# A change to a kernel

A Trainium2 kernel in Tile. Each change is traced through the code before it is run; then its result is given, and at the end why.

## The inputs

From the reference program:

~~~python
D_MODEL = 1024
BATCH = 1
SEQ = 512
DEPTH = 2
GRID_W = 64
CTX_LEN = 256
N_MIXERS = 4
HEAD_DIM = 64
ROPE_BASE = 10000.0
RMS_EPS = 1e-6
D_FF = ((8 * D_MODEL // 3 + 255) // 256) * 256
N_MOD = 6
DA_HEADS = D_MODEL // (2 * HEAD_DIM)
DA_VDIM = 2 * HEAD_DIM
Q_BLOCK = 128
SC_WIDTH = 3
WA_HEADS = D_MODEL // HEAD_DIM
WA_KV_HEADS = 4
WINDOW = 128
W_BLOCK = WINDOW
HG_EXPAND = 128
HG_HEADS = D_MODEL // HG_EXPAND
HG_DK = HG_EXPAND
HG_DV = D_MODEL // HG_HEADS
HG_FDIM = HG_HEADS * HG_DK
CHUNK = 64
kernel_name = 'hybrid_interleaved_diffusion_block'
_drawn_inputs = setup_inputs
def setup_inputs(seed: int = 0) -> dict:
    key = jax.random.key(seed)
    keys = jax.random.split(key, 32)
    counter = [0]
    def nrm(shape, scale):
        k = keys[counter[0]]
        counter[0] += 1
        return jax.random.normal(k, shape, jnp.float32) * scale
    D, F = D_MODEL, D_FF
    nA, nB, nC, nD = n_layers_of(0), n_layers_of(1), n_layers_of(2), n_layers_of(3)
    wa_cols = (WA_HEADS + 2 * WA_KV_HEADS) * HEAD_DIM
    return {
        'x': nrm((BATCH, SEQ, D), 1.0),
        'c': nrm((BATCH, D), 1.0),
        'ctx': nrm((BATCH, CTX_LEN, D), 1.0),
        'c_ctx': nrm((D,), 1.0),
        'ada_w': nrm((DEPTH, D, N_MOD * D), 0.5 * D ** -0.5),
        'ada_b': nrm((DEPTH, N_MOD * D), 0.02),
        'norm1_g': 1.0 + nrm((DEPTH, D), 0.02),
        'norm2_g': 1.0 + nrm((DEPTH, D), 0.02),
        'ffn_w_in': nrm((DEPTH, D, 2 * F), D ** -0.5),
        'ffn_w_out': nrm((DEPTH, F, D), F ** -0.5),
        'final_g': 1.0 + nrm((D,), 0.02),
        'da_wqkv': nrm((nA, D, 3 * D), D ** -0.5),
        'da_lambda': nrm((nA, 4, HEAD_DIM), 0.1),
        'da_subln_g': 1.0 + nrm((nA, DA_VDIM), 0.02),
        'da_wo': nrm((nA, D, D), D ** -0.5),
        'sc_w_in': nrm((nB, D, 3 * D), D ** -0.5),
        'sc_conv_w': nrm((nB, SC_WIDTH, D), SC_WIDTH ** -0.5),
        'sc_w_out': nrm((nB, D, D), D ** -0.5),
        'wa_wqkv': nrm((nC, D, wa_cols), D ** -0.5),
        'wa_sinks': nrm((nC, WA_HEADS), 0.5),
        'wa_wo': nrm((nC, WA_HEADS * HEAD_DIM, D), D ** -0.5),
        'hg_w_in': nrm((nD, D, 5 * D), D ** -0.5),
        'hg_lb': nrm((2, DEPTH, HG_FDIM), 0.1),
        'hg_gnorm_g': 1.0 + nrm((nD, HG_DV), 0.02),
        'hg_wo': nrm((nD, D, D), D ** -0.5),
    }
def setup_inputs(seed=0):
    import zlib
    import numpy as np
    out = dict(_drawn_inputs(seed))
    spreads = {}
    factors = {'norm1_g': 4.739,
     'norm2_g': 6.482,
     'final_g': 2.941,
     'da_lambda': 4.038,
     'da_subln_g': 8.0}
    for name, (base, spread) in spreads.items():
        noise = np.random.default_rng([zlib.crc32(name.encode()), seed]).standard_normal(out[name].shape)
        drawn = base * np.exp(spread * noise) if base else spread * noise
        out[name] = jnp.asarray(drawn.astype(out[name].dtype))
    for name, factor in factors.items():
        out[name] = (out[name] * factor).astype(out[name].dtype)
    return out
~~~

## The kernel

This version passes the check below. Parts that the changes do not touch are left out, as marked.

~~~python
import math
from contextlib import ExitStack
import numpy as np
import concourse.bass as bass
import concourse.tile as tile
from concourse import mybir
from concourse.masks import make_identity
from concourse._compat import with_exitstack
F32 = mybir.dt.float32
F32R = mybir.dt.float32r
AF = mybir.ActivationFunctionType
ALU = mybir.AluOpType
AX = mybir.AxisListType
PSUM = bass.MemoryType.PSUM
P = 128
EPS = 1e-6
LAM_INIT = 0.8 - 0.6 * math.exp(-0.3 * 0)
@with_exitstack
def block_kernel(
    es: ExitStack,
    tc: tile.TileContext,
    x, c, ctx, c_ctx, ada_w, ada_b, norm1_g, norm2_g, ffn_w_in, ffn_w_out, final_g,
    da_wqkv, da_lambda, da_subln_g, da_wo, sc_w_in, sc_conv_w, sc_w_out,
    rope_cos, rope_sin, out,
):
    nc = tc.nc
    T = x.shape[1]
    C = ctx.shape[1]
    D = x.shape[2]
    F = ffn_w_out.shape[1]
    DB, FB, TB, CB = D // P, F // P, T // P, C // P
    KV = T + C
    KB = KV // P
    NH = D // P
    HD = 64
    H2 = T // 2
    halves = ((0, H2), (H2, T))
    const = es.enter_context(tc.tile_pool(name="const", bufs=1))
    wp = es.enter_context(tc.tile_pool(name="wp", bufs=3))
    def split(hi, lo, src):
        nc.scalar.copy(hi, src)
        nc.vector.tensor_tensor(lo, src, hi.bitcast(F32), op=ALU.subtract)
    def split_w(raw, w, name):
        hi = wp.tile([P, 1024], F32R, tag="whi", name=f"whi_{name}")
        lo = wp.tile([P, 1024], F32R, tag="wlo", name=f"wlo_{name}")
        split(hi[:, :w], lo[:, :w], raw[:, :w])
        return hi, lo
    def load_w(src, name):
        n, ncol = src.shape[0] // P, src.shape[1]
        w = n * ncol
        raw = wp.tile([P, 1024], F32, tag="raw", name=f"raw_{name}")
        nc.sync.dma_start(
            raw[:, :w].rearrange("p (k c) -> p k c", c=ncol),
            src.rearrange("(k p) c -> p k c", p=P),
        )
        return tuple(
            t[:, :w].rearrange("p (k c) -> p k c", c=ncol) for t in split_w(raw, w, name)
        )
    def mm3(ps, sh, sl, mh, ml, start, stop):
        nc.tensor.matmul(ps, sh, mh, start=start, stop=False)
        nc.tensor.matmul(ps, sh, ml, start=False, stop=False)
        nc.tensor.matmul(ps, sl, mh, start=False, stop=stop)
    def gemm_block(ps, ws, mov):
        n, k = len(mov), 0
        for wh, wl in ws:
            for i in range(wh.shape[1]):
                mm3(ps, wh[:, i, :], wl[:, i, :], mov[k][0], mov[k][1], k == 0, k == n - 1)
                k += 1
    def cut(mov, a, b):
        return [(h[:, a:b], l[:, a:b]) for h, l in mov]
    st1 = const.tile([P, P], F32, name="st1")
    st2 = const.tile([P, P], F32, name="st2")
    nc.vector.memset(st1, 0.0)
    nc.vector.memset(st2, 0.0)
# ... lines 75 to 80 stand in the diff
    nc.vector.memset(ones_f, 1.0)
    ones_r = const.tile([P, P], F32R, name="ones_r")
# ... lines 83 to 133 stand in the diff
        rl = ap.tile([P, 4], F32, tag="rl", name=f"rl{name}")[:, :n]
        nc.vector.tensor_copy(rh, r)
        nc.vector.tensor_tensor(rl, r, rh.bitcast(F32), op=ALU.subtract)
        ps = psB.tile([P, 512], F32, tag=tag, name=f"spr{name}")[:, :n * P]
        for i, q in enumerate((rh.bitcast(F32), rl)):
            dg = ap.tile([P, 4, P], F32R, tag=f"dg{i}", bufs=1, name=f"dg{i}{name}")[:, :n, :]
            nc.gpsimd.tensor_tensor(
                dg, ident[:, None, :].to_broadcast([P, n, P]), q[:, :, None].to_broadcast([P, n, P]),
                op=ALU.mult,
            )
            nc.tensor.matmul(ps, ones_r, dg.rearrange("p a b -> p (a b)"), start=(i == 0), stop=(i == 1))
        return ps
    def nat_rstd(src, tag, name):
        nb = len(src)
        ss = ap.tile([P, 8], F32, tag="ss", name=f"ss{name}")
        for t in range(nb):
# ... lines 150 to 156 stand in the diff
        nc.vector.tensor_scalar(v, v, 1.0 / D, EPS, op0=ALU.mult, op1=ALU.add)
        r = ap.tile([P, 4], F32, tag="sr", name=f"sr{name}")[:, :nb]
        nc.gpsimd.tensor_tensor(r, v, mhalf[:, :nb], op=ALU.pow)
        ps = spread(r, nb, "pt", name)
        o = ap.tile([P, 512], F32, tag=tag, bufs=1, name=f"rs{name}")[:, :nb * P]
        nc.vector.tensor_copy(o, ps)
        return o
    def norm_apply(pool, tag, dst, src, rstd, a, b, n):
        t = pool.tile([P, 512], F32, tag=tag, name="na")[:, :n]
        nc.vector.scalar_tensor_tensor(t, src, a, rstd, op0=ALU.mult, op1=ALU.mult)
        nc.scalar.activation(dst[0], t, AF.Identity, bias=b)
# ... lines 168 to 186 stand in the diff
            for i in range(4):
                kb = 4 * hf + i
                for n, w in enumerate((hi, lo)):
                    nc.tensor.matmul(
                        pm, cst[:, kb, :], w[:, i * 256:(i + 1) * 256],
                        start=(kb == 0 and n == 0), stop=(kb == DB - 1 and n == 1),
                    )
        mr = ap.tile([4, 256], F32, tag="mr", bufs=1, name=f"mr{k}")
        nc.vector.tensor_copy(mr, pm)
        pt = psB.tile([P, 512], F32, tag="pt", name=f"pmt{k}")[:, :8].rearrange("p (s c) -> p s c", c=4)
        for s in range(2):
            nc.tensor.transpose(pt[:, s, :], mr[:, s * P:(s + 1) * P], ident[0:4, 0:4])
        nc.vector.reduce_sum(out=m0[:, k], in_=pt.rearrange("p s (m h) -> p s m h", h=2), axis=AX.X)
        nc.vector.tensor_tensor(
# ... lines 201 to 258 stand in the diff
        nc.vector.tensor_tensor(lamr[:, 2 * i, :], lamr[:, 2 * i, :], lamr[:, 2 * i + 1, :], op=ALU.mult)
        nc.vector.reduce_sum(out=ld[:, i:i + 1], in_=lamr[:, 2 * i, :], axis=AX.X)
# ... lines 261 to 267 stand in the diff
            nc.sync.dma_start(raw, ada_w[l, k * P:(k + 1) * P, j * D:(j + 1) * D])
            s = sil[:, 0, k:k + 1]
            if k == 0:
# ... lines 271 to 276 stand in the diff
                ps[:, k:k + 1], acc[:, k * P:(k + 1) * P], ones_f[:, 0:1], start=True, stop=True
            )
# ... lines 279 to 284 stand in the diff
        r = ap.tile([P, T], F32, tag="rt", name=f"rt{name}")
        s = ap.tile([P, T], F32, tag="sw", bufs=1, name=f"sw{name}")
        if scale is None:
            nc.scalar.copy(r, ps)
        else:
            nc.scalar.activation(r, ps, AF.Copy, scale=scale)
        nc.vector.stream_shuffle(s, r, SWAP)
        nc.gpsimd.tensor_tensor(r, r, rcos, op=ALU.mult)
        nc.gpsimd.tensor_tensor(s, s, rsin, op=ALU.mult)
        nc.gpsimd.tensor_tensor(r, r, s, op=ALU.add)
        return r
    def halves_to(dst, src, both):
        for m in range(2):
            s = src[64 * m:64 * m + 64]
            for d in range(2):
                o = dst[m][64 * d:64 * d + 64]
                nc.sync.dma_start(
                    o.bitcast(F32), (s if both else s[:, d, :]).bitcast(F32)
                )
    def finish_q(h, ps):
        r = rope(ps, HD ** -0.5, f"q{h}")
        qt = ap.tile([P, 2, T], F32R, tag="qt", bufs=1, name=f"qt{h}")
        split(qt[:, 0, :], qt[:, 1, :], r)
        q = [ap.tile([P, 2, T], F32R, tag=f"qs{m}", name=f"qs{h}_{m}") for m in range(2)]
        halves_to(q, qt, True)
        return q
    def finish_k(h, ps, psc):
        r = rope(ps, None, f"k{h}")
        kt = ap.tile([P, 2, KV], F32R, tag="qt", bufs=1, name=f"kt{h}")
        split(kt[:, 0, T:], kt[:, 1, T:], psc)
        split(kt[:, 0, :T], kt[:, 1, :T], r)
        ks = [ap.tile([P, KV], F32R, tag=f"ks{m}", name=f"ks{h}_{m}") for m in range(2)]
        halves_to(ks, kt, False)
        return ks
    def finish_v(g, t, ps):
        vh = ap.tile([P, 256], F32R, tag=f"vh{t}", name=f"vh{g}_{t}")
# ... lines 321 to 355 stand in the diff
        for pr in range(2):
            pts = []
            for kh in range(2):
                pts.append(
                    (ap.tile([P, 3, 256], F32R, tag="pth", bufs=3, name=f"pth{h}_{pr}_{kh}"),
                     ap.tile([P, 3, 256], F32R, tag="ptl", bufs=3, name=f"ptl{h}_{pr}_{kh}"))
                )
            for s in range(2):
                qb = 2 * pr + s
                e = []
                mx = ap.tile([P, 2], F32, tag="mx", bufs=3, name=f"mx{h}_{qb}")
                for m in range(2):
                    S = psB.tile([P, 1024], F32, tag="S", name=f"S{h}_{qb}_{m}")
                    for a, b in ((0, 512), (512, KV)):
                        for j in range(2):
                            nc.tensor.matmul(
                                S[:, a:b], q[m][:, j, qb * P:(qb + 1) * P], ks[m][:, a:b],
                                start=(j == 0), stop=(j == 1),
                            )
                    nc.vector.tensor_reduce(
                        out=mx[:, m:m + 1], in_=S[:, :KV], axis=AX.X, op=ALU.max, negate=True
                    )
                    em = ap.tile([P, KV], F32, tag="e", bufs=3, name=f"e{h}_{qb}_{m}")
                    nc.scalar.activation(
                        em, S[:, :KV], AF.Exp, bias=mx[:, m:m + 1], accum_out=den[:, m, qb:qb + 1]
                    )
                    e.append(em)
                rr = ap.tile([P, 1], F32, tag="rr", bufs=3, name=f"rr{h}_{qb}")
                nc.vector.reciprocal(rr, den[:, 1, qb:qb + 1])
                nc.vector.scalar_tensor_tensor(
                    rr, rr, nlam, den[:, 0, qb:qb + 1], op0=ALU.mult, op1=ALU.mult
                )
                nc.vector.scalar_tensor_tensor(e[0], e[1], rr, e[0], op0=ALU.mult, op1=ALU.add)
                for kh in range(2):
                    pt = psB.tile([P, 512], F32, tag="pt", name=f"pt{h}_{qb}_{kh}")[:, :3 * P]
                    for i in range(3):
                        k = 3 * kh + i
# ... lines 393 to 398 stand in the diff
                mm3(po, vs[k][0][:, vc], vs[k][1][:, vc], ph[:, k % 3, :], pl[:, k % 3, :], k == 0, k == KB - 1)
            nc.scalar.copy(O[:, pr * 256:(pr + 1) * 256], po)
        sq = ap.tile([P, T], F32, tag="sq", bufs=1, name=f"sq{h}")
        nc.gpsimd.tensor_tensor(sq, O, O, op=ALU.mult)
        ps = psB.tile([P, 512], F32, tag="acc", name=f"pq{h}")[:, :TB]
        for t in range(TB):
            nc.tensor.matmul(
                ps[:, t:t + 1], sq[:, t * P:(t + 1) * P], ones_f[:, 0:1], start=True, stop=True
            )
        v = ap.tile([P, 4], F32, tag="sv", name=f"sv{h}")
        nc.vector.tensor_tensor(v, den[:, 0, :], den[:, 0, :], op=ALU.mult)
        nc.vector.scalar_tensor_tensor(v, v, EPS * P, ps, op0=ALU.mult, op1=ALU.add)
        r = ap.tile([P, 4], F32, tag="sr", name=f"sr{h}")
        nc.gpsimd.tensor_tensor(r, v, mhalf[:, :TB], op=ALU.pow)
# ... lines 413 to 433 stand in the diff
    for k in range(DB):
        nc.sync.dma_start(XT[k], xt_dram[k])
    NA = NH - 2
    onb = tc.alloc_tile_pool(name="onb", bufs=1, side="right", reuse_waits="tile")
    ona = tc.alloc_tile_pool(name="ona", bufs=1, side="right", reuse_waits="tile")
    O = []
# ... lines 440 to 455 stand in the diff
    psC = es.enter_context(tc.tile_pool(name="psC", bufs=8, space=PSUM, reuse_waits="tile"))
    lp = es.enter_context(tc.tile_pool(name="lp", bufs=2, reuse_waits="tile"))
    wob = [load_w(da_wo[0, NA * P:, 512 * i:512 * (i + 1)], f"wob{i}") for i in range(2)]
    def wo_rest(a, b):
        for k in range(DB):
            wh, wl = wob[k // 4]
            cs = slice((k % 4) * P, (k % 4 + 1) * P)
            ps = psC.tile([P, 512], F32, tag="acc", name=f"pob{k}_{a}")[:, :b - a]
            gemm_block(ps, [(wh[:, :, cs], wl[:, :, cs])], cut(O[NA:], a, b))
            residual(ps, k, 0, 2, a, b)
    def norm_half(pool, ps_pool, l, A, jsh, dst, a, b):
        n = b - a
        acc = pool.tile([P, H2], F32, tag="nacc", name="nacc")
        for k in range(DB):
            if k == 0:
                nc.scalar.activation(acc, XT[k][:, a:b], AF.Square)
            else:
                sq = pool.tile([P, H2], F32, tag="nsq", name="nsq")
                nc.scalar.activation(sq, XT[k][:, a:b], AF.Square)
                nc.gpsimd.tensor_tensor(acc, acc, sq, op=ALU.add)
        pn = ps_pool.tile([P, 512], F32, tag="acc", name="pn")[:, :n]
        nc.tensor.matmul(pn, ones_f, acc, start=True, stop=True)
        rs = pool.tile([P, H2], F32, tag="nrs", name="nrs")
        nc.scalar.activation(rs, pn, AF.Sqrt, scale=1.0 / D, bias=EPS)
        nc.vector.reciprocal(rs, rs)
        for k in range(DB):
            norm_apply(
                pool, "na", (dst[k][0][:, a:b], dst[k][1][:, a:b]), XT[k][:, a:b], rs,
                A[:, k:k + 1], mod[l][:, 8 * jsh + k:8 * jsh + k + 1], n,
            )
    def norm_gain(l, gains, jsh):
        A = const.tile([P, DB], F32, name=f"A{l}_{jsh}")
        nc.vector.scalar_tensor_tensor(
            A, mod[l][:, 8 * jsh + 8:8 * jsh + 16], 1.0, gains, op0=ALU.add, op1=ALU.mult
        )
        return A
    def new_h(pool, name):
        return [(pool.tile([P, T], F32R, name=f"{name}h{k}"), pool.tile([P, T], F32R, name=f"{name}l{k}"))
                for k in range(DB)]
    def out_gemm(src, mov, l, j, nlast, ps_pool, name, after):
        nk = len(mov)
        last = []
        for k in range(DB):
            ws = [load_w(src[k0 * P:min(k0 + 8, nk) * P, P * k:P * (k + 1)], f"{name}{k}_{k0}")
                  for k0 in range(0, nk, 8)]
            if k >= DB - nlast:
                last.append((k, ws))
                continue
            ps = ps_pool.tile([P, 512], F32, tag="acc", name=f"po_{name}{k}")
            gemm_block(ps, ws, mov)
            residual(ps, k, l, j, 0, T)
        for a, b in halves:
            for k, ws in last:
                ps = ps_pool.tile([P, 512], F32, tag="acc", name=f"po_{name}{k}_{a}")[:, :b - a]
                gemm_block(ps, ws, cut(mov, a, b))
                residual(ps, k, l, j, a, b)
            after(a, b)
    def ffn_in(l, pool, ps_pool, U, hs, extra):
        for k in range(FB):
            wa = load_w(ffn_w_in[l, :, P * k:P * (k + 1)], f"fa{l}_{k}")
            wb = load_w(ffn_w_in[l, :, F + P * k:F + P * (k + 1)], f"fb{l}_{k}")
            for a, b in halves if k == 0 else ((0, T),):
                n = b - a
                mov = cut(hs, a, b)
                pa = ps_pool.tile([P, 512], F32, tag="acc", name=f"pa{k}")[:, :n]
                gemm_block(pa, [wa], mov)
                pb = ps_pool.tile([P, 512], F32, tag="acc", name=f"pb{k}")[:, :n]
                gemm_block(pb, [wb], mov)
                s = pool.tile([P, 512], F32, tag="t0", name="sl")[:, :n]
                nc.scalar.activation(s, pa, AF.Silu)
# ... lines 526 to 533 stand in the diff
    h2_pool = tc.alloc_tile_pool(name="h2p", bufs=1, side="right", reuse_waits="tile")
    hs = new_h(h2_pool, "h2")
    A = norm_gain(0, n2g[0], 3)
    for a, b in halves:
        wo_rest(a, b)
# ... lines 539 to 545 stand in the diff
    hs = new_h(h1_pool, "h1")
    A = norm_gain(1, n1g[1], 0)
    out_gemm(ffn_w_out[0], U, 0, 5, 1, psC, "fo0_", lambda a, b: norm_half(lp, psC, 1, A, 0, hs, a, b))
    up.release()
    yp = tc.alloc_tile_pool(name="yp", bufs=1, reuse_waits="tile")
    Y = new_h(yp, "y")
    for k in range(DB):
        ws = [(nm, load_w(sc_w_in[0, :, o + P * k:o + P * (k + 1)], f"sc{nm}{k}"))
              for nm, o in (("c", D), ("u", 2 * D), ("b", 0))]
        pss = {nm: psC.tile([P, 512], F32, tag="acc", name=f"ps{nm}{k}") for nm, _ in ws}
        for a, b in halves if k == 0 else ((0, T),):
            for nm, w in ws:
                gemm_block(pss[nm][:, a:b], [w], cut(hs, a, b))
        cg = lp.tile([P, T], F32, tag="t0", name="cg")
        nc.scalar.copy(cg, pss["c"])
        z = lp.tile([P, T], F32, tag="t1", name="z")
        nc.vector.tensor_tensor(z, cg, pss["u"], op=ALU.mult)
        v = lp.tile([P, T], F32, tag="na", name="cv")
        nc.vector.tensor_scalar(v, z, convw[1][:, k:k + 1], None, op0=ALU.mult)
        nc.vector.scalar_tensor_tensor(
            v[:, 1:T], z[:, 0:T - 1], convw[0][:, k:k + 1], v[:, 1:T], op0=ALU.mult, op1=ALU.add
        )
        nc.vector.scalar_tensor_tensor(
            v[:, 0:T - 1], z[:, 1:T], convw[2][:, k:k + 1], v[:, 0:T - 1], op0=ALU.mult, op1=ALU.add
        )
        nc.vector.tensor_tensor(v, v, pss["b"], op=ALU.mult)
        split(Y[k][0], Y[k][1], v)
    h1_pool.release()
    h3_pool = tc.alloc_tile_pool(name="h3p", bufs=1, side="right", reuse_waits="tile")
    hs3 = new_h(h3_pool, "h3")
    A3 = norm_gain(1, n2g[1], 3)
    out_gemm(sc_w_out[0], Y, 1, 2, 2, psC, "so", lambda a, b: norm_half(lp, psC, 1, A3, 3, hs3, a, b))
# ... lines 578 to 584 stand in the diff
    nc.sync.dma_start(gf, final_g[None, :].to_broadcast([P, D]))
    on = [fp.tile([P, D], F32, name=f"on{t}") for t in range(TB)]
    fs = fp.tile([P, TB, 4], F32, name="fs")
    parts = ((0, 4), (4, 7), (7, 8))
    def gather(t, j):
        k0, k1 = parts[j]
        n = (k1 - k0) * P
        pt = psC.tile([P, 512], F32, tag="acc", name=f"ptf{t}_{j}")[:, :n]
        for k in range(k0, k1):
            nc.tensor.transpose(pt[:, (k - k0) * P:(k - k0 + 1) * P], XT[k][:, t * P:(t + 1) * P], ident)
        junk = fp.tile([P, 512], F32, tag="junk", bufs=2, name="fjunk")[:, :n]
        nc.scalar.activation(junk, pt, AF.Square, accum_out=fs[:, t, j:j + 1])
        nc.vector.tensor_tensor(on[t][:, k0 * P:k1 * P], pt, gf[:, k0 * P:k1 * P], op=ALU.mult)
    def finish(a, b):
        ts = range(a // P, b // P)
        for t in ts:
            for j in range(2):
                if a == 0:
                    gather(t, j)
                    gather(t + TB // 2, j)
            gather(t, 2)
        s = fp.tile([P, 2], F32, tag=f"s{a}", name=f"s{a}")
        nc.vector.reduce_sum(out=s, in_=fs[:, a // P:b // P, 0:3], axis=AX.X)
        nc.scalar.activation(s, s, AF.Sqrt, scale=1.0 / D, bias=EPS)
        nc.vector.reciprocal(s, s)
        for i, t in enumerate(ts):
            nc.vector.tensor_scalar(on[t], on[t], s[:, i:i + 1], None, op0=ALU.mult)
            nc.sync.dma_start(out[0, t * P:(t + 1) * P, :], on[t])
    out_gemm(ffn_w_out[1], U, 1, 5, 1, psC, "fo1_", finish)
    up.release()
    fp.release()
    xt_pool.release()
_INS = ['x', 'c', 'ctx', 'c_ctx', 'ada_w', 'ada_b', 'norm1_g', 'norm2_g', 'ffn_w_in', 'ffn_w_out',
        'final_g', 'da_wqkv', 'da_lambda', 'da_subln_g', 'da_wo', 'sc_w_in', 'sc_conv_w', 'sc_w_out']
# ... lines 619 to 629 left out
def kernel(**inputs):
    import concourse.bacc as _bacc
    from concourse.bass_utils import run_bass_kernel_spmd as _run
    nc = _bacc.Bacc("TRN2", target_bir_lowering=False, num_devices=1, dynamic_dma_scratch_size=1024)
    arrays, args = {}, []
    def given(name, a):
        arrays[f"in_{name}_dram"] = a
        args.append(
            nc.dram_tensor(f"in_{name}_dram", a.shape, mybir.dt.from_np(a.dtype), kind="ExternalInput").ap()
# ... lines 639 to 645 left out
    args.append(nc.dram_tensor("out_0_dram", shape, F32, kind="ExternalOutput").ap())
# ... lines 647 to 650 left out
~~~

## The check

Each version is built for the chip and then run in the instruction-level simulator with its race detector on. The run must end, and the outputs must be finite and agree with the reference within bounds. A version can fail by a data race, a semaphore race, a deadlock, NaN or inf, wrong values, a read of memory that it has not written, or a refusal by the build. The simulator fills memory that was never written with NaN and refuses most reads of bytes that still belong to an earlier tile. Tile gives a tile its slot at its first write; tiles of one tag take their slots in the order in which the code first writes them, while other ready work may be reordered; a deadlock over slots is found when the kernel is built.

## Change 1, to the kernel above

~~~diff
--- before.py
+++ after.py
@@ -75,6 +75,8 @@
     rows = lambda v: v.rearrange("(j p) -> j p", p=P)
     nc.sync.dma_start(st1[0:8, :], rows(c[0]))
     nc.sync.dma_start(st1[8:16, :], rows(c_ctx))
+    nc.sync.dma_start(st1[16:64, :], rows(ada_b[0]))
+    nc.sync.dma_start(st1[64:72, :], rows(norm1_g[0]))
     ident = const.tile([P, P], F32, name="ident")
     make_identity(nc, ident)
     ones_f = const.tile([P, P], F32, name="ones_f")
@@ -83,51 +85,50 @@
     nc.vector.tensor_copy(ones_r, ones_f)
     mhalf = const.tile([P, 8], F32, name="mhalf")
     nc.vector.memset(mhalf, -0.5)
-    h_pool = tc.alloc_tile_pool(name="hp", bufs=1, side="right", reuse_waits="tile")
-    ap = tc.alloc_tile_pool(name="ap", bufs=2, reuse_waits="tile")
-    psB = tc.alloc_tile_pool(name="psB", bufs=2, space=PSUM, reuse_waits="tile")
+    h_pool = tc.alloc_tile_pool(name="hp", bufs=1, side="right")
+    ap = tc.alloc_tile_pool(name="ap", bufs=2)
+    psB = tc.alloc_tile_pool(name="psB", bufs=2, space=PSUM)
     hx = [(h_pool.tile([P, T], F32R, name=f"hh{k}"), h_pool.tile([P, T], F32R, name=f"hl{k}"))
           for k in range(DB)]
     hc = [(h_pool.tile([P, C], F32R, name=f"ch{k}"), h_pool.tile([P, C], F32R, name=f"cl{k}"))
           for k in range(DB)]
     xt_dram = nc.dram_tensor("xt_spill", [DB, P, T], F32, kind="Internal").ap()
-    def nat(src, t, f, tag, bufs, name):
-        n = ap.tile([P, 512], F32, tag=tag, bufs=bufs, name=name)
-        nc.sync.dma_start(n, src[0, t * P:(t + 1) * P, f * 512:(f + 1) * 512])
+    def load_ada0(k):
+        raws = []
+        for hf in range(2):
+            raw = wp.tile([P, 1024], F32, tag="raw", name=f"raw_a{k}_{hf}")
+            rv = raw.rearrange("p (k s c) -> p k s c", s=2, c=P)
+            for s in range(2):
+                nc.sync.dma_start(
+                    rv[:, :, s, :],
+                    ada_w[0, hf * 512:(hf + 1) * 512, s * D + k * P:s * D + (k + 1) * P]
+                    .rearrange("(k p) c -> p k c", p=P),
+                )
+            raws.append(raw)
+        return raws
+    def nat(src, t, tag, bufs, name):
+        n = ap.tile([P, D], F32, tag=tag, bufs=bufs, name=name)
+        nc.sync.dma_start(n, src[0, t * P:(t + 1) * P, :])
         return n
-    xslot = [("pth", 3)] * 3 + [("ptl", 3)] * 3 + [("e", 3)] * 2
-    xn = [[nat(x, t, f, *xslot[2 * t + f], f"xn{t}_{f}") for f in range(2)] for t in range(TB)]
-    for l in range(2):
-        nc.sync.dma_start(st1[16 + 48 * l:64 + 48 * l, :], rows(ada_b[l]))
-        nc.sync.dma_start(st2[8 * l:8 * l + 8, :], rows(norm1_g[l]))
-        nc.sync.dma_start(st2[16 + 8 * l:24 + 8 * l, :], rows(norm2_g[l]))
-    for j in range(3):
-        nc.sync.dma_start(st2[32 + 8 * j:40 + 8 * j, :], rows(sc_conv_w[0, j]))
-    nc.sync.dma_start(st2[56:57, :], da_subln_g)
+    raws0 = load_ada0(0)
+    xn = [nat(x, t, tag, bufs, f"xn{t}")
+          for t, (tag, bufs) in enumerate((("araw", 2), ("araw", 2), ("ada", 1), ("qt", 1)))]
+    cn = [nat(ctx, t, f"qs{t}", 2, f"cn{t}") for t in range(CB)]
     def to_columns(st, name):
         v = const.tile([P, P], F32, name=name)
         pv = psB.tile([P, 512], F32, tag="pt", name=f"ps_{name}")[:, :P]
         nc.tensor.transpose(pv, st, ident)
         nc.vector.tensor_copy(v, pv)
         return v
-    pc = psB.tile([P, 512], F32, tag="pt", name="pc")[:, :16]
-    nc.tensor.transpose(pc, st1[0:16, :], ident[0:16, 0:16])
+    V1 = to_columns(st1, "V1")
     sil = const.tile([P, 2, DB], F32, name="sil")
-    nc.scalar.activation(sil.rearrange("p a b -> p (a b)"), pc, AF.Silu)
+    nc.scalar.activation(sil.rearrange("p a b -> p (a b)"), V1[:, 0:16], AF.Silu)
     cst = const.tile([P, DB, 4], F32R, name="cst")
     for i in range(2):
         nc.vector.tensor_copy(cst[:, :, 2 * i], sil[:, i, :])
         nc.vector.tensor_tensor(
             cst[:, :, 2 * i + 1], sil[:, i, :], cst[:, :, 2 * i].bitcast(F32), op=ALU.subtract
         )
-    V1 = to_columns(st1, "V1")
-    V2 = to_columns(st2, "V2")
-    adab = [V1[:, 16:64], V1[:, 64:112]]
-    n1g = [V2[:, 0:8], V2[:, 8:16]]
-    n2g = [V2[:, 16:24], V2[:, 24:32]]
-    convw = [V2[:, 32:40], V2[:, 40:48], V2[:, 48:56]]
-    gsub = const.tile([P, 1], F32, name="gsub")
-    nc.vector.tensor_scalar(gsub, V2[:, 56:57], (1.0 - LAM_INIT) * math.sqrt(P), None, op0=ALU.mult)
     mod = [const.tile([P, 48], F32, name=f"mod{l}") for l in range(2)]
     def spread(r, n, tag, name):
         rh = ap.tile([P, 4], F32R, tag="rh", name=f"rh{name}")[:, :n]
@@ -150,7 +151,8 @@
             for f in range(2):
                 junk = ap.tile([P, 512], F32, tag="sq", bufs=1, name=f"junk{name}")
                 nc.scalar.activation(
-                    junk, src[t][f], AF.Square, accum_out=ss[:, t + 4 * f:t + 4 * f + 1]
+                    junk, src[t][:, f * 512:(f + 1) * 512], AF.Square,
+                    accum_out=ss[:, t + 4 * f:t + 4 * f + 1],
                 )
         v = ap.tile([P, 4], F32, tag="sv", name=f"sv{name}")[:, :nb]
         nc.vector.tensor_tensor(v, ss[:, :nb], ss[:, 4:4 + nb], op=ALU.add)
@@ -168,19 +170,8 @@
         nc.vector.scalar_tensor_tensor(dst[1], t, b, dst[0].bitcast(F32), op0=ALU.add, op1=ALU.subtract)
     m0 = const.tile([P, DB, 2, 2], F32, name="m0")
     A0 = const.tile([P, DB, 2], F32, name="A0")
-    bias0 = adab[0][:, 0:16].rearrange("p (s k) -> p k s", s=2)
-    def ada0(k):
-        raws = []
-        for hf in range(2):
-            raw = wp.tile([P, 1024], F32, tag="raw", name=f"raw_a{k}_{hf}")
-            rv = raw.rearrange("p (k s c) -> p k s c", s=2, c=P)
-            for s in range(2):
-                nc.sync.dma_start(
-                    rv[:, :, s, :],
-                    ada_w[0, hf * 512:(hf + 1) * 512, s * D + k * P:s * D + (k + 1) * P]
-                    .rearrange("(k p) c -> p k c", p=P),
-                )
-            raws.append(raw)
+    bias0 = V1[:, 16:32].rearrange("p (s k) -> p k s", s=2)
+    def ada0(k, raws):
         pm = psB.tile([P, 512], F32, tag="pt", name=f"pm{k}")[0:4, 0:256]
         for hf in range(2):
             hi, lo = split_w(raws[hf], 1024, f"a{k}_{hf}")
@@ -201,58 +192,72 @@
             m0[:, k], m0[:, k], bias0[:, k, :, None].to_broadcast([P, 2, 2]), op=ALU.add
         )
         nc.vector.tensor_scalar(
-            A0[:, k], m0[:, k, 1], 1.0, n1g[0][:, k:k + 1], op0=ALU.add, op1=ALU.mult
+            A0[:, k], m0[:, k, 1], 1.0, V1[:, 64 + k:65 + k], op0=ALU.add, op1=ALU.mult
         )
     rx = nat_rstd(xn, "sw", "x")
+    rc = nat_rstd(cn, "rsc", "c")
     XT0 = [ap.tile([P, T], F32, tag=f"Or{k}", bufs=1, name=f"XT{k}") for k in range(DB)]
-    vps = psB.tile([P, 1024], F32, tag="S", name="vps")
-    qps = psB.tile([P, 1024], F32, tag="S", name="qps")
-    kps = [psB.tile([P, 512], F32, tag="acc", name=f"kps{i}") for i in range(2)]
+    vps = [psB.tile([P, 1024], F32, tag="S", name=f"vps{i}") for i in range(2)]
+    qps = psB.tile([P, 512], F32, tag="acc", name="qps")
+    kps = psB.tile([P, 512], F32, tag="acc", name="kps")
+    kcps = vps[1][:, 512:768]
     for k in range(DB):
+        raws = raws0 if k == 0 else load_ada0(k)
+        raw = wp.tile([P, 1024], F32, tag="raw", name=f"raw_w0_{k}")
+        qkv = da_wqkv[0, k * P:(k + 1) * P, :].rearrange("p (s c) -> p s c", s=3)
+        nc.sync.dma_start(raw[:, 0:256].rearrange("p (s c) -> p s c", s=2), qkv[:, 0:2, 0:P])
+        nc.sync.dma_start(raw[:, 256:512], qkv[:, 2, 0:256])
         pt = psB.tile([P, 512], F32, tag="pt", name=f"ptx{k}")
         for t in range(TB):
-            nc.tensor.transpose(
-                pt[:, t * P:(t + 1) * P], xn[t][k // 4][:, (k % 4) * P:(k % 4 + 1) * P], ident
-            )
+            nc.tensor.transpose(pt[:, t * P:(t + 1) * P], xn[t][:, k * P:(k + 1) * P], ident)
         nc.scalar.copy(XT0[k], pt)
-        nc.sync.dma_start(xt_dram[k], XT0[k])
-        ada0(k)
-        raw = wp.tile([P, 1024], F32, tag="raw", name=f"raw_w0_{k}")
-        nc.sync.dma_start(
-            raw[:, :768].rearrange("p (s c) -> p s c", s=3),
-            da_wqkv[0, k * P:(k + 1) * P, :].rearrange("p (s c) -> p s c", s=3)[:, :, 0:256],
-        )
+        ada0(k, raws)
         norm_apply(ap, "rt", hx[k], XT0[k], rx, A0[:, k, 0:1], m0[:, k, 0, 0:1], T)
-        wh, wl = split_w(raw, 768, f"w0_{k}")
+        wh, wl = split_w(raw, 512, f"w0_{k}")
         for t in range(TB):
             mm3(
-                vps[:, t * 256:(t + 1) * 256],
+                vps[0][:, t * 256:(t + 1) * 256],
                 hx[k][0][:, t * P:(t + 1) * P], hx[k][1][:, t * P:(t + 1) * P],
-                wh[:, 512:768], wl[:, 512:768], k == 0 and t % 2 == 0, k == DB - 1 and t % 2 == 1,
+                wh[:, 256:512], wl[:, 256:512], k == 0 and t % 2 == 0, k == DB - 1 and t % 2 == 1,
             )
-        for i in range(2):
-            for o, ps in ((0, qps[:, i * 512:(i + 1) * 512]), (256, kps[i])):
-                ws = slice(o + i * P, o + (i + 1) * P)
-                mm3(ps, wh[:, ws], wl[:, ws], hx[k][0], hx[k][1], k == 0, k == DB - 1)
+        for o, ps in ((0, qps), (P, kps)):
+            mm3(ps, wh[:, o:o + P], wl[:, o:o + P], hx[k][0], hx[k][1], k == 0, k == DB - 1)
+        pt = psB.tile([P, 512], F32, tag="pt", name=f"ptc{k}")[:, :C]
+        for t in range(CB):
+            nc.tensor.transpose(pt[:, t * P:(t + 1) * P], cn[t][:, k * P:(k + 1) * P], ident)
+        norm_apply(ap, "rt", hc[k], pt, rc, A0[:, k, 1:2], m0[:, k, 0, 1:2], C)
+        for t in range(CB):
+            mm3(
+                vps[1][:, t * 256:(t + 1) * 256],
+                hc[k][0][:, t * P:(t + 1) * P], hc[k][1][:, t * P:(t + 1) * P],
+                wh[:, 256:512], wl[:, 256:512], k == 0 and t % 2 == 0, k == DB - 1 and t % 2 == 1,
+            )
+        mm3(kcps, wh[:, P:2 * P], wl[:, P:2 * P], hc[k][0], hc[k][1], k == 0, k == DB - 1)
     rcos = ap.tile([P, T], F32, name="rcos", bufs=1)
     rsin = ap.tile([P, T], F32, name="rsin", bufs=1)
     nc.sync.dma_start(rcos, rope_cos)
     nc.sync.dma_start(rsin, rope_sin)
-    cslot = [("e", 3), ("e", 3), ("pth", 3), ("ptl", 3)]
-    cn = [[nat(ctx, t, f, *cslot[2 * t + f], f"cn{t}_{f}") for f in range(2)] for t in range(CB)]
-    rc = nat_rstd(cn, "sq", "c")
-    for k in range(DB):
-        pt = psB.tile([P, 512], F32, tag="pt", name=f"ptc{k}")[:, :C]
-        for t in range(CB):
-            nc.tensor.transpose(
-                pt[:, t * P:(t + 1) * P], cn[t][k // 4][:, (k % 4) * P:(k % 4 + 1) * P], ident
-            )
-        norm_apply(ap, "rt", hc[k], pt, rc, A0[:, k, 1:2], m0[:, k, 0, 1:2], C)
     lamr = ap.tile([P, 4, HD], F32, name="lamr", bufs=1)
     nc.sync.dma_start(
         lamr.rearrange("p a b -> p (a b)"),
         da_lambda.rearrange("o a b -> o (a b)").to_broadcast([P, 4 * HD]),
     )
+    for k in range(DB):
+        nc.sync.dma_start(xt_dram[k], XT0[k])
+    nc.sync.dma_start(st2[0:48, :], rows(ada_b[1]))
+    nc.sync.dma_start(st2[48:56, :], rows(norm1_g[1]))
+    for l in range(2):
+        nc.sync.dma_start(st2[56 + 8 * l:64 + 8 * l, :], rows(norm2_g[l]))
+    for j in range(3):
+        nc.sync.dma_start(st2[72 + 8 * j:80 + 8 * j, :], rows(sc_conv_w[0, j]))
+    nc.sync.dma_start(st2[96:97, :], da_subln_g)
+    V2 = to_columns(st2, "V2")
+    adab = [V1[:, 16:64], V2[:, 0:48]]
+    n1g = [V1[:, 64:72], V2[:, 48:56]]
+    n2g = [V2[:, 56:64], V2[:, 64:72]]
+    convw = [V2[:, 72:80], V2[:, 80:88], V2[:, 88:96]]
+    gsub = const.tile([P, 1], F32, name="gsub")
+    nc.vector.tensor_scalar(gsub, V2[:, 96:97], (1.0 - LAM_INIT) * math.sqrt(P), None, op0=ALU.mult)
     nlam = const.tile([P, 1], F32, name="nlam")
     ld = ap.tile([P, 2], F32, name="ld", bufs=1)
     for i in range(2):
@@ -261,7 +266,7 @@
     nc.scalar.activation(ld, ld, AF.Exp)
     nc.vector.tensor_tensor(nlam, ld[:, 1:2], ld[:, 0:1], op=ALU.subtract)
     nc.vector.tensor_scalar(nlam, nlam, -LAM_INIT, None, op0=ALU.add)
-    def ada_vec(l, j, pool, ps_pool):
+    def ada_steps(l, j, pool, ps_pool):
         acc = pool.tile([P, D], F32, tag="ada", bufs=1, name=f"ada{l}_{j}")
         for k in range(DB):
             raw = pool.tile([P, D], F32, tag="araw", name=f"araw{l}_{j}_{k}")
@@ -271,6 +276,8 @@
                 nc.vector.tensor_scalar(acc, raw, s, None, op0=ALU.mult)
             else:
                 nc.vector.scalar_tensor_tensor(acc, raw, s, acc, op0=ALU.mult, op1=ALU.add)
+            if k < DB - 1:
+                yield
         ps = ps_pool.tile([P, 512], F32, tag="acc", name=f"pada{l}_{j}")[:, :DB]
         for k in range(DB):
             nc.tensor.matmul(
@@ -279,6 +286,10 @@
         nc.vector.tensor_tensor(
             mod[l][:, 8 * j:8 * j + 8], ps, adab[l][:, 8 * j:8 * j + 8], op=ALU.add
         )
+        yield
+    def steps(*gens):
+        for g in gens:
+            yield from g
     On = [None] * NH
     SWAP = [i ^ 16 for i in range(32)]
     def rope(ps, scale, name):
@@ -321,35 +332,44 @@
         vl = ap.tile([P, 256], F32R, tag=f"vl{t}", name=f"vl{g}_{t}")
         split(vh, vl, ps)
         return vh, vl
-    def proj_v(g, ts):
+    def v_load(g):
         cols = slice(2 * D + 256 * g, 2 * D + 256 * (g + 1))
-        ws = [load_w(da_wqkv[0, a * 512:(a + 1) * 512, cols], f"wv{g}_{a}") for a in range(2)]
-        vs = []
-        for t in ts:
-            src, o = (hx, t * P) if t < TB else (hc, (t - TB) * P)
-            ps = psB.tile([P, 512], F32, tag="acc", name=f"psv{g}_{t}")[:, :256]
-            for k in range(DB):
-                wh, wl = ws[k // 4]
-                mm3(
-                    ps, src[k][0][:, o:o + P], src[k][1][:, o:o + P], wh[:, k % 4, :], wl[:, k % 4, :],
-                    k == 0, k == DB - 1,
-                )
-            vs.append(finish_v(g, t, ps))
-        return vs
-    def proj_q(h):
-        w = load_w(da_wqkv[0, :, P * h:P * (h + 1)], f"wq{h}")
+        return [load_w(da_wqkv[0, a * 512:(a + 1) * 512, cols], f"wv{g}_{a}") for a in range(2)]
+    def v_tile(g, t, ws):
+        src, o = (hx, t * P) if t < TB else (hc, (t - TB) * P)
+        ps = psB.tile([P, 512], F32, tag="acc", name=f"psv{g}_{t}")[:, :256]
+        for k in range(DB):
+            wh, wl = ws[k // 4]
+            mm3(
+                ps, src[k][0][:, o:o + P], src[k][1][:, o:o + P], wh[:, k % 4, :], wl[:, k % 4, :],
+                k == 0, k == DB - 1,
+            )
+        return finish_v(g, t, ps)
+    V, Q, K = {}, {}, {}
+    def proj_qk_steps(h):
+        wq = load_w(da_wqkv[0, :, P * h:P * (h + 1)], f"wq{h}")
+        yield
+        wk = load_w(da_wqkv[0, :, D + P * h:D + P * (h + 1)], f"wk{h}")
         ps = psB.tile([P, 512], F32, tag="acc", name=f"psq{h}")
-        gemm_block(ps, [w], hx)
-        return finish_q(h, ps)
-    def proj_k(h, ps=None):
-        w = load_w(da_wqkv[0, :, D + P * h:D + P * (h + 1)], f"wk{h}")
+        gemm_block(ps, [wq], hx)
+        Q[h] = finish_q(h, ps)
+        yield
+        ps = psB.tile([P, 512], F32, tag="acc", name=f"psk{h}")
+        gemm_block(ps, [wk], hx)
         psc = psB.tile([P, 512], F32, tag="acc", name=f"pskc{h}")[:, :C]
-        gemm_block(psc, [w], hc)
-        if ps is None:
-            ps = psB.tile([P, 512], F32, tag="acc", name=f"psk{h}")
-            gemm_block(ps, [w], hx)
-        return finish_k(h, ps, psc)
-    def attend(h, q, ks, vs):
+        gemm_block(psc, [wk], hc)
+        K[h] = finish_k(h, ps, psc)
+        yield
+    def proj_v_steps(g):
+        V[g] = []
+        ws = v_load(g)
+        yield
+        for t in range(KB):
+            V[g].append(v_tile(g, t, ws))
+            if t % 2 == 0:
+                yield
+    def attend(h, between):
+        q, ks, vs = Q[h], K[h], V[h // 2]
         vc = slice((h % 2) * P, (h % 2) * P + P)
         O = ap.tile([P, T], F32, tag=f"Or{h}", bufs=1, name=f"O{h}")
         den = ap.tile([P, 2, TB], F32, tag="den", name=f"den{h}")
@@ -393,6 +413,7 @@
                         nc.tensor.transpose(pt[:, i * P:(i + 1) * P], e[0][:, k * P:(k + 1) * P], ident)
                     cs = slice(s * P, (s + 1) * P)
                     split(pts[kh][0][:, :, cs], pts[kh][1][:, :, cs], pt.rearrange("p (k c) -> p k c", c=P))
+                between()
             po = psB.tile([P, 512], F32, tag="acc", name=f"po{h}_{pr}")[:, :256]
             for k in range(KB):
                 ph, pl = pts[k // 3]
@@ -413,21 +434,24 @@
         rs = spread(r, TB, "acc", f"o{h}")
         nc.vector.scalar_tensor_tensor(O, O, gsub, rs, op0=ALU.mult, op1=ALU.mult)
         On[h] = O
-    G = NH // 2
-    vs = [finish_v(0, t, vps[:, t * 256:(t + 1) * 256]) for t in range(TB)]
-    q01 = [finish_q(i, qps[:, i * 512:(i + 1) * 512]) for i in range(2)]
-    k01 = [proj_k(i, kps[i]) for i in range(2)]
-    vs += proj_v(0, range(TB, KB))
-    cur = (vs, q01, k01)
-    for g in range(G):
-        vs, qq, kk = cur
-        for i in range(2):
-            attend(2 * g + i, qq[i], kk[i], vs)
-        if g + 1 < G:
-            vs = proj_v(g + 1, range(KB))
-            qk = [(proj_q(2 * g + 2 + i), proj_k(2 * g + 2 + i)) for i in range(2)]
-            cur = (vs, [a for a, _ in qk], [b for _, b in qk])
-            ada_vec(0, 2 + g, ap, psB)
+    V[0] = [finish_v(0, t, vps[t // TB][:, (t % TB) * 256:(t % TB + 1) * 256]) for t in range(KB)]
+    Q[0] = finish_q(0, qps)
+    K[0] = finish_k(0, kps, kcps)
+    proj = steps(*(
+        st for h in range(1, NH)
+        for st in ([proj_qk_steps(h)] + ([proj_v_steps((h + 1) // 2)] if h % 2 and h + 1 < NH else []))
+    ))
+    adas = steps(*(ada_steps(0, j, ap, psB) for j in (2, 3, 4)))
+    def fill():
+        for _ in range(2):
+            next(proj, None)
+        next(adas, None)
+    for h in range(NH - 1):
+        attend(h, fill)
+    for _ in adas:
+        pass
+    for _ in proj:
+        pass
     h_pool.release()
     xt_pool = tc.alloc_tile_pool(name="xtp", bufs=1, side="right", reuse_waits="tile")
     XT = [xt_pool.tile([P, T], F32, name=f"XR{k}") for k in range(DB)]
@@ -440,16 +464,27 @@
     for h in range(NH):
         op = ona if h < NA else onb
         O.append((op.tile([P, T], F32R, name=f"oh{h}"), op.tile([P, T], F32R, name=f"ol{h}")))
-    for h in range(NH):
-        split(O[h][0], O[h][1], On[h])
     def residual(ps, k, l, j, a, b):
         g = mod[l][:, 8 * j + k:8 * j + k + 1]
         nc.vector.scalar_tensor_tensor(XT[k][:, a:b], ps, g, XT[k][:, a:b], op0=ALU.mult, op1=ALU.add)
-    for k in range(DB):
-        w = load_w(da_wo[0, :NA * P, P * k:P * (k + 1)], f"woa{k}")
-        ps = psB.tile([P, 512], F32, tag="acc", name=f"poa{k}")
-        gemm_block(ps, [w], O[:NA])
-        residual(ps, k, 0, 2, 0, T)
+    def wo_first():
+        w = load_w(da_wo[0, :NA * P, 0:P], "woa0")
+        for h in range(NA):
+            split(O[h][0], O[h][1], On[h])
+        yield
+        for k in range(DB):
+            nxt = load_w(da_wo[0, :NA * P, P * (k + 1):P * (k + 2)], f"woa{k + 1}") if k + 1 < DB else None
+            ps = psB.tile([P, 512], F32, tag="acc", name=f"poa{k}")
+            gemm_block(ps, [w], O[:NA])
+            residual(ps, k, 0, 2, 0, T)
+            w = nxt
+            yield
+    wo = wo_first()
+    attend(NH - 1, lambda: (next(wo, None), next(wo, None)))
+    for _ in wo:
+        pass
+    for h in range(NA, NH):
+        split(O[h][0], O[h][1], On[h])
     ona.release()
     ap.release()
     psB.release()
@@ -526,8 +561,11 @@
                 u = pool.tile([P, 512], F32, tag="t1", name="uu")[:, :n]
                 nc.vector.tensor_tensor(u, s, pb, op=ALU.mult)
                 split(U[k][0][:, a:b], U[k][1][:, a:b], u)
-            if k >= 1 and k % 2 == 0 and extra:
-                ada_vec(*extra.pop(0), pool, ps_pool)
+            if extra is not None:
+                for _ in range(4):
+                    next(extra, None)
+        for _ in extra or ():
+            pass
     def new_u(pool, l):
         return [(pool.tile([P, T], F32R, name=f"uh{l}_{k}"), pool.tile([P, T], F32R, name=f"ul{l}_{k}"))
                 for k in range(FB)]
@@ -539,7 +577,7 @@
         norm_half(lp, psC, 0, A, 3, hs, a, b)
     up = tc.alloc_tile_pool(name="up0", bufs=1, reuse_waits="tile")
     U = new_u(up, 0)
-    ffn_in(0, lp, psC, U, hs, [(0, 5)] + [(1, j) for j in range(6)])
+    ffn_in(0, lp, psC, U, hs, steps(*(ada_steps(l, j, lp, psC) for l, j in [(0, 5)] + [(1, j) for j in range(6)])))
     h2_pool.release()
     onb.release()
     h1_pool = tc.alloc_tile_pool(name="h1p", bufs=1, side="right", reuse_waits="tile")
@@ -578,7 +616,7 @@
     yp.release()
     up = tc.alloc_tile_pool(name="up1", bufs=1, reuse_waits="tile")
     U = new_u(up, 1)
-    ffn_in(1, lp, psC, U, hs3, [])
+    ffn_in(1, lp, psC, U, hs3, None)
     h3_pool.release()
     fp = tc.alloc_tile_pool(name="fp", bufs=1, side="right", reuse_waits="tile")
     gf = fp.tile([P, D], F32, name="gf")
~~~

### Trace

1. Diff in order.
 - `st1` takes `ada_b[0]` in rows 16:64 and `norm1_g[0]` in 64:72.
 - Pools `hp`, `ap` and `psB` lose `reuse_waits="tile"`.
 - `load_ada0` is split from `ada0` (tag `raw`). `nat` now loads whole [P,1024] rows into tags `araw`, `ada`, `qt`, `qs0` and `qs1`.
 - `V1` moves early; `V2` moves after the first GEMM loop, with new rows in `st2`.
 - Context norm, context V and context K of head 0 join the loop: `vps[0]`, `vps[1]` (tag `S`), `qps`, `kps` (tag `acc`), `kcps = vps[1][:, 512:768]`, and a new tag `rsc`.
 - `ada_vec`, `proj_v`, `proj_q` and `proj_k` become generators. `attend` calls `between()` after each query block; `fill` advances `proj` twice and `adas` once.
 - The output projection becomes `wo_first`, run inside the last `attend`. `ffn_in` advances the ada generator four times per k.

2. Who writes the columns of `V1`? `silu` reads 0:16, `bias0` 16:32, and `V1[:, 64 + k:65 + k]` reads norm1. `st1` is zeroed whole, then rows 0:8, 8:16, 16:64 and 64:72 are loaded, all before `to_columns(st1, "V1")`. In `st2`, 0:48, 48:56, 56:72, 72:96 and 96:97 match the later slices, 97 columns in use. These indices agree.

3. Does `kcps` break accumulation in `vps[1]`? A [P,1024] fp32 tile covers two banks, columns 0:512 and 512:1024. Context V for t=0,1 uses 0:256 and 256:512, with `k == 0 and t % 2 == 0` as its only start; `kcps` starts alone in the second bank. The Trainium skill's PSUM page says a start clears the written bits of its whole bank on the quadrants written. So t=1 finds clear bits and overwrites, and `kcps` is in another bank. `vps[0]` starts at t=0 and t=2, one per bank. Sound. PSUM totals 2×2 banks for `S`, 2 for `acc` and 2 for `pt`: eight.

4. Do the weight slots block in the first loop? Tag `raw` has 3 slots. At k=0 `raws0` takes two and `raw_w0_0` takes the third. At k=1, `load_ada0(1)` waits for the two `raws0` tiles, whose readers in `ada0(0, ...)` come earlier. At k=7 the same pattern holds. Every needed release lies earlier in the code, so this closes.

5. Do the borrowed slots for `xn` and `cn` end in time? `xn[3]` holds `qt` (1 slot) until its transpose at k=7; `qt0` comes later. `cn0` holds one `qs0` slot, Q[0] takes the other, and Q[1] can follow once `cn0` has been transposed at k=7. `rx` holds `sw`, last read by `norm_apply` at k=7, before `rope` writes it. All closed.

6. How far do the generators run? `proj_qk_steps` yields three times. `proj_v_steps` yields after its load and after t=0, 2, 4; t=5 runs on the following `next`, which continues into the next generator. The order is qk1, v1, qk2, qk3, v2, and so on. `between()` stands in the `for s` loop, so an `attend` makes 2×2 = 4 calls, or 8 steps.
 - attend(0): 1 wq1; 2 Q[1]; 3 K[1]; 4 load v1; 5 t0; 6 t1,t2; 7 t3,t4; 8 t5 and wq2.
 - attend(1): 9 Q[2]; 10 K[2]; 11 wq3; 12 Q[3]; 13 K[3]; 14 load v2; 15 `psv2_0`; 16 `psv2_1` and `psv2_2`.
 So Q[1], K[1] and V[1] exist before they are read.

7. Does Q[3], step 12, block? It is written in the second call of attend(1). Tag `qs0` has the default two slots, `ap` having `bufs=2`, held by Q[1] and Q[2]. Q[3] waits for Q[1], still read in `q[m][:, j, qb * P:(qb + 1) * P]` for qb=2 and 3. Those S matmuls use tags `S`, `mx`, `e`, `pt`, `pth` and `ptl`, none of them held by Q[3], so they can be scheduled ahead. K[3] likewise waits for K[1], read last at qb=3, and `kt3` waits for `qt3`. After qb=3 all of these clear. This is a stall, not a cycle; any `acc` tile held by K[3] is then freed.

8. Does V[2], steps 15 and 16, block? `finish_v` writes `vh = ap.tile([P, 256], F32R, tag=f"vh{t}", ...)` with no `bufs`, so each `vh{t}` has two slots.
 - `vh0`: V[0][0] takes the first, V[1][0] (step 5) the second. V[2][0] is the third and waits for one to be released.
 - V[1] is read by attend(2) and attend(3), later still. V[0] is read by attend(1), since `vs = V[h // 2]` gives V[0] for h=1.
 - The last reads of V[0] are in `mm3(po, vs[k][0][:, vc], ...)` for pr=1, which writes `po1_1`. That code comes after the fourth `between()`, hence after steps 15 and 16.

9. Can `po1_1` go first? It is `psB.tile([P, 512], F32, tag="acc", name=f"po{h}_{pr}")`, tag `acc`, two slots. `v_tile` also uses `acc`. First writes of that tag in code order are `psv2_0`, `psv2_1`, `psv2_2`, then `pada0_2` (attend(1)'s fourth call is ada step 8), then `po1_1`.
 - `psv2_0` takes one slot. Its evacuation `split(vh, vl, ps)` needs a `vh0` slot, so V[0][0] must be released.
 - `psv2_1` takes the other slot, and its evacuation needs V[0][1] released.
 - `psv2_2` needs an `acc` slot, which neither gives up.
 - V[0][0] and V[0][1] are released only after `po1_1`, which needs an `acc` slot after `psv2_2`.
 The chain closes: `psv2_0` → `vh0` → V[0][0] → `po1_1` → `acc` → `psv2_0`. Reordering other ready work does not help, because every link is a slot or a data dependence and tiles of one tag are first written in code order.

10. Is the same shape absent in attend(0)? There V[1] found the second `vh{t}` slots free, so `psv1_*` drained and `po0_1` got its turn. The cycle first arises in attend(1).

11. Remaining places. In `wo_first` one weight block is prefetched, two of three slots, and its `acc` tiles drain into `XT[k]` without waiting on attend(7), since O[0..5] are already split. The ada generator in `ffn_in` has 7×8 = 56 steps, and the trailing `for _ in extra or ()` drains any left. Neither adds a fault.

12. Weighing: columns, banks and early slots hold. The cycle over `acc` and `vh0`/`vh1` in attend(1) is fixed by code order and two-slot tags, so it would be met on every schedule and already when the kernel is built. The forecast is a deadlock.

Verdict before the run: it deadlocks (chance of passing: 4 in 100).

### Result

The version deadlocked.

~~~text
DeadlockException: Deadlock detected!
Tile ada0_3_2264 (needed by I-2267, InstTensorScalarPtr from kernel.py::276) is waiting for a slot of tag 'ada' of pool 'ap' (bufs=1); all of that tag's slots are held by ada0_2_1129.
Tile araw0_3_2_2529 (needed by I-2530, InstDMACopy from kernel.py::273) is waiting for a slot of tag 'araw' of pool 'ap' (bufs=2); all of that tag's slots are held by araw0_3_0_2265, araw0_3_1_2416.
Tile whi_wk4_2303 (needed by I-2305, InstTensorCopy from kernel.py::41) is waiting for a slot of tag 'whi' of pool 'wp' (bufs=3); all of that tag's slots are held by whi_wq4_2260, whi_wv2_0_1942, whi_wv2_1_1948.
Tile vh2_0_2013 (needed by I-2015, InstTensorCopy from kernel.py::41) is waiting for a slot of tag 'vh0' of pool 'ap' (bufs=2); all of that tag's slots are held by vh0_0_979, vh1_0_1331.
Tile raw_wv3_0_2633 (needed by I-2634, InstDMACopy from kernel.py::52) is waiting for a slot of tag 'raw' of pool 'wp' (bufs=3); all of that tag's slots are held by raw_wk4_2301, raw_wk5_2482, raw_wq5_2476.
Tile psv2_2_2046 (needed by I-2047, InstMatmult from kernel.py::60) is waiting for a slot of tag 'acc' of pool 'psB' (bufs=2); all of that tag's slots are held by psv2_0_1988, psv2_1_2017.
Tile vh2_1_2042 (needed by I-2044, InstTensorCopy from kernel.py::41) is waiting for a slot of tag 'vh1' of pool 'ap' (bufs=2); all of that tag's slots are held by vh0_1_983, vh1_1_1360.
Tile pth2_0_1_2136 (needed by I-2169, InstTensorCopy from kernel.py::41) is waiting for a slot of tag 'pth' of pool 'ap' (bufs=3); all of that tag's slots are held by pth1_1_0_1835, pth1_1_1_1837, pth2_0_0_2134.
Tile pt2_2_0_2464 (needed by I-2465, InstMatmult from kernel.py::413) is waiting for a slot of tag 'pt' of pool 'psB' (bufs=2); all of that tag's slots are held by pt2_0_1_2165, pt2_1_1_2295.
[cut]
~~~

## Trying a fix

Steps 8 and 9 found this fault. `psv2_2_2046` wants `acc`, held by `psv2_0_1988` and `psv2_1_2017`; `vh2_0_2013` and `vh2_1_2042` want slots still held by `vh0_0_979` and `vh0_1_983`. No printed line names `po1_1`. Pacing must supply the cure; `fill` outruns the heads.

~~~diff
--- before.py
+++ after.py
@@ -438,8 +438,4 @@
     Q[0] = finish_q(0, qps)
     K[0] = finish_k(0, kps, kcps)
-    proj = steps(*(
-        st for h in range(1, NH)
-        for st in ([proj_qk_steps(h)] + ([proj_v_steps((h + 1) // 2)] if h % 2 and h + 1 < NH else []))
-    ))
     adas = steps(*(ada_steps(0, j, ap, psB) for j in (2, 3, 4)))
     def fill():
@@ -448,8 +444,12 @@
         next(adas, None)
     for h in range(NH - 1):
+        proj = steps(
+            proj_qk_steps(h + 1),
+            *([proj_v_steps(h // 2 + 1)] if h % 2 == 0 and h + 2 < NH else []),
+        )
         attend(h, fill)
+        for _ in proj:
+            pass
     for _ in adas:
-        pass
-    for _ in proj:
         pass
     h_pool.release()
~~~

Each head now issues only the next head's Q and K, and even heads the next V. V[2] starts in attend(2), after `po1_1`; Q[h+1] and K[h+1] replace head h-1, so the later run-ahead of Q[5] goes too. Seven yields fit eight advances, and no tile is added. The remaining risk is what the deadlock hid: the last attend beside `wo_first`, or accuracy. These look sound on the printed lines. Chance of passing: 80 in 100.

The patched version passed the check.

The pass confirms that pacing per head cures the fault for the check, and bears out the forecast on `wo_first` and accuracy; the patched version was not run on a chip. "even heads the next V" does not hold for head 6, which has none left. That `po1_1` stands in the chain is an inference, since no printed line names it; the `pth` line shows `pth1_1_0` and `pth1_1_1`, which the matmuls into `po1_1` read, still held. Given up is work taken ahead: in heads 1, 3, 5 and 6 the last two `between()` calls find no step of `proj`.

## Why change 1 failed

By the check's statement, tiles of one tag are first written in code order, so a tile may wait only for releases that do not depend on a later tile of its own tag. Before the change, `proj_v(g + 1, range(KB))` stood after both `attend` calls of pair `g`: every reader of the older V, with its `acc` tile, came earlier in the code.

On a chip. The build stops while the instructions are being ordered, so no program exists and nothing reaches a chip.

The trace in hindsight. The forecast was right, and by the real cause. Steps 6, 8 and 9 hold and decided it: the recount of sixteen steps leads to the holders that the message shows. `ada0_2` still being held agrees with step 9, where `pada0_2` stands in the `acc` order between `psv2_2` and `po1_1`. Step 7's stall is not shown as a cause: no `qs0` or `qs1` wait is among the printed lines, though the message is cut. The patched version passed with `wo_first` and `ffn_in` as changed, which bears out step 11.

To carry over. When projections for later heads are interleaved into attention by generators, count the steps per head and compare each tile's slot count with the versions whose last read is still to come. A prefetch whose tiles share a tag with a tile that the last reader of the old version needs, and stand before it in code order, can close a slot cycle: it does so when those tiles fill the tag while their release waits for the old version's slots.
